# A change to a kernel

A Trainium2 kernel in raw Bass. Each change is traced through the code before it is run; then its result is given, and at the end why.

## The inputs

From the reference program:

~~~python
D_MODEL = 1024
BATCH = 1
SEQ = 512
DEPTH = 2
HEAD_DIM = 64
SB_HEADS = 4
MLA_HEADS = 4
RWKV_HEADS = 8
SB_WIDTH = SB_HEADS * HEAD_DIM
MLA_WIDTH = MLA_HEADS * HEAD_DIM
RWKV_WIDTH = RWKV_HEADS * HEAD_DIM
MIX_WIDTH = SB_WIDTH + MLA_WIDTH + RWKV_WIDTH
MLA_Q_LORA = 192
MLA_KV_LORA = 128
MLA_NOPE_DIM = 64
MLA_ROPE_DIM = 32
MLA_V_DIM = HEAD_DIM
ROPE_THETA = 10000.0
RWKV_DECAY_LORA = 64
RWKV_AAA_LORA = 64
RWKV_GATE_LORA = 128
RWKV_GN_EPS = 64e-5
SB_COLS = 3 * SB_WIDTH
MLA_COLS = MLA_Q_LORA + MLA_KV_LORA + MLA_ROPE_DIM
RWKV_COLS = 3 * RWKV_WIDTH + RWKV_DECAY_LORA + RWKV_AAA_LORA + RWKV_GATE_LORA
IN_COLS = SB_COLS + MLA_COLS + RWKV_COLS
D_FF = 2816
CONV_WIDTH = 3
Q_BLOCK = 128
LN_EPS = 1e-5
RMS_EPS = 1e-6
DEEPNORM_ALPHA = (2 * DEPTH) ** 0.25
DEEPNORM_BETA = (8 * DEPTH) ** -0.25
N_MIXERS = 2
N_LAYERS_A = (DEPTH + N_MIXERS - 1) // N_MIXERS
N_LAYERS_B = DEPTH // N_MIXERS
LRU_WIDTH = D_MODEL
LRU_HEADS = 4
CONV_WIDTH_2 = 4
LRU_C = 8.0
def setup_inputs(seed=0):
    out = dict(first_inputs(seed))
    for name, value in second_inputs(seed + 1).items():
        if name != "x":
            out[name + "_2"] = value
    return out
def setup_inputs(seed=0):
    import zlib
    import numpy as np
    out = dict(_drawn_inputs(seed))
    spreads = {}
    factors = {'mla_q_norm': 8.0,
     'mla_kv_norm': 8.0,
     'rwkv_w2': 8.0,
     'rwkv_a0': 7.211,
     'rwkv_k_k': 5.611,
     'rwkv_k_a': 4.78,
     'rwkv_gn_g': 8.0,
     'rwkv_gn_b': 8.0,
     'ffn_conv_b': 8.0,
     'norm_mix_g_2': 3.414,
     'lru_b_y_2': 8.0,
     'lru_b_in_2': 5.911,
     'lru_conv_b_2': 5.516,
     'lru_b_a_2': 8.0,
     'lru_b_x_2': 8.0,
     'lru_b_out_2': 22.199,
     'norm_ffn_g_2': 3.641,
     'pool_scale_2': 4.137}
    for name, (base, spread) in spreads.items():
        noise = np.random.default_rng([zlib.crc32(name.encode()), seed]).standard_normal(out[name].shape)
        drawn = base * np.exp(spread * noise) if base else spread * noise
        out[name] = __import__('jax').numpy.asarray(drawn.astype(out[name].dtype))
    for name, factor in factors.items():
        out[name] = (out[name] * factor).astype(out[name].dtype)
    return out
~~~

## The kernel

This version passes the check below. Parts that the changes do not touch are left out, as marked.

~~~python
from contextlib import ExitStack, contextmanager
import numpy as np
import concourse.bass as bass
from concourse import mybir
F32 = mybir.dt.float32
F32R = mybir.dt.float32r
I32 = mybir.dt.int32
ALU = mybir.AluOpType
ACT = mybir.ActivationFunctionType
AX_X = mybir.AxisListType.X
P = 128
S = 512
D = 1024
KT = D // P
# ... lines 15 to 32 left out
C_WO = 26
C_FFN = []
_s = C_WO + KT
# ... lines 36 to 40 left out
C_Y, C_IN, C_AX, C_OUT, C_F0 = 0, 8, 16, 20, 28
# ... lines 42 to 49 left out
class Place:
    def __init__(self, pair0, use0, special):
        self.pair0, self.use0, self.special = pair0, use0, special
    def chunk(self, s, i=0):
        return self.pair0 * 2 + s + i * 2
# ... lines 55 to 110 left out
class Chain:
# ... lines 112 to 119 left out
    def loop(self, count, calls):
        base, n = self.base, self.n
        with self.eng.Fori(0, count) as i:
# ... lines 123 to 126 left out
def build(nc, x_in, stream, mod_stream, vecs1, vecs2, consts, out):
    ctx = ExitStack()
    with ctx:
# ... lines 130 to 159 left out
        norm_sum = at("norm_sum", [P, S], krv_at)
        norm_sq = at("norm_sq", [P, S], krv_at + 2048)
        sq = at("sq", [P, 2, S], krv_at + 4096)
# ... lines 163 to 250 left out
        dbank = [ctx.enter_context(nc.psum_tensor(f"dense{i}", [P, S], F32)) for i in range(2)]
        aux = [ctx.enter_context(nc.psum_tensor(f"aux{i}", [P, S], F32)) for i in range(6)]
# ... lines 253 to 268 left out
        pe_chunk = sem("pe_chunk")
# ... lines 270 to 276 left out
        sq_ready, sums_tile, sums_pe = sem("sq_ready"), sem("sums_tile"), sem("sums_pe")
        var_ready, sd_ready, stat_ready, rows_pe = (sem("var_ready"), sem("sd_ready"),
                                                    sem("stat_ready"), sem("rows_pe"))
        n_mul, n_aff = sem("n_mul"), sem("n_aff")
# ... lines 281 to 341 left out
        def _(sp):
# ... lines 343 to 360 left out
            first = C_FFN[0][0]
            with sp.Fori(0, DEPTH) as layer:
                n0 = layer * LC + 2
                with sp.Fori(0, first // 2) as i:
# ... lines 365 to 367 left out
                with sp.Fori(0, MODS) as i:
                    for j in range(2):
                        load(n0 + first + i * 2 + j, j)
# ... lines 371 to 373 left out
                with sp.Fori(0, (LC - first) // 2 - MODS) as i:
                    for j in range(2):
                        load(n0 + first + 2 * MODS + i * 2 + j, j)
            with sp.Fori(0, LC2 // 2 - 1) as i:
# ... lines 378 to 384 left out
        def _(pe):
            def split_product(o, w, w_rows, k_rhs, first, last):
# ... lines 387 to 389 left out
                pe.matmul(o, a, h, start=first, stop=False)
                pe.matmul(o, a, l, start=False, stop=False)
                return pe.matmul(o, b, h, start=False, stop=last)
            def dense(pl, s, i, h, l, tiles=KT, tile_sem=None, tile_at=0, part=None):
                slot = s % 2
                pe.wait_ge(lo_done, pl.chunk(s, i) + 1)
# ... lines 396 to 401 left out
                if k == tiles - 1:
                    m.then_inc(pe_chunk, 1)
            def section(pl, s, count, h, l, tiles=KT, tile_sem=None, tile_at=0, extra=None,
                        late=None, part=None):
                for j in range(2):
                    dense(pl, s + j, 0, h, l, tiles, tile_sem if j == 0 else None, tile_at, part)
                    if late:
                        late(j)
                if count > 2:
                    with pe.Fori(1, count // 2) as i:
                        for j in range(2):
                            dense(pl, s + j, i, h, l, tiles)
                            if extra:
# ... lines 415 to 426 stand in the diff
                    for t in range(BLOCKS):
                        m = pe.matmul(aux[4 + n][:, t * P:(t + 1) * P],
                                      stat[:, 2 + n, t:t + 1].to_broadcast([P, P]),
                                      const("ident"), start=True, stop=True)
                m.then_inc(rows_pe, 1)
            def latent(L, pl):
                pe.wait_ge(in_landed, 32)
                pe.wait_ge(csq_ready, L + 1)
                pe.matmul(aux[0][:], const("ones"), csq[:, 0, :], start=True, stop=False)
                pe.matmul(aux[0][:], const("ones", slice(0, 64)), csq[0:64, 1, :],
                          start=False, stop=True)
                pe.matmul(aux[1][:], const("ones"), csq[:, 2, :], start=True, stop=True)\
                  .then_inc(c_ms, 1)
# ... lines 440 to 444 left out
                pe.wait_ge(lo_done, pl.chunk(C_UP + 1) + 1)
# ... lines 446 to 468 left out
                m.then_inc(pe_chunk, 2)
            def attention(L, pl):
# ... lines 471 to 508 left out
                def lora(n):
                    if n == 0:
                        pe.wait_ge(lo_done, pl.chunk(C_LORA) + 1)
                        pe.wait_ge(ll_ready, L * 2 + 2)
                    if n < 2:
                        pe.wait_ge(bank_free[n], pl.use(C_WO + n))
# ... lines 515 to 519 left out
                    split_product(dbank[n % 2][:], (slot, col), r, (xh[r, t, :], xl[r, t, :]),
                                  True, True).then_inc(lora_pe if n < 11 else pe_chunk, 1)
# ... lines 522 to 556 left out
            def recurrence_block(B, b, half):
# ... lines 558 to 561 left out
                for n, src in enumerate((Bh, K, V)):
                    for p in range(4):
                        m = pe.transpose(aux[n][:, p * P:(p + 1) * P], src[:, p, :],
# ... lines 565 to 608 left out
                for h in range(8):
                    pe.matmul(aux[0][:, h * 64:(h + 1) * 64], nT[:, 4 * (h % 2) + h // 2, :],
                              tV[:, h * 64:(h + 1) * 64], start=(h == 0), stop=False,
                              skip_group_check=True)
                for c in range(2):
# ... lines 614 to 616 left out
                    for p in range(4):
                        m = pe.matmul(aux[0][rows, p * P:(p + 1) * P], A[:, p, rows],
                                      s_in[:, p, :], start=False, stop=(p == 3),
                                      skip_group_check=True)
                    m.then_inc(u0_pe, 1)
                    for p in range(4):
                        cols = slice(p * P, (p + 1) * P)
                        pe.matmul(aux[2][:, cols], tK[rows, cols], tV[rows, cols],
                                  start=(p == 0), stop=False, skip_group_check=True)
# ... lines 626 to 633 left out
                    for p in range(4):
                        cols = slice(p * P, (p + 1) * P)
                        m = pe.matmul(aux[2][:, cols], tB[rows, cols], uu[rows, cols],
                                      start=False, stop=(p == 3), skip_group_check=True)
                    m.then_inc(s_pe, 1)
                for p in range(4):
# ... lines 640 to 642 left out
                    pe.matmul(o, uu[:, cols], lbT[:, p:p + 5:4, :], start=(p % 2 == 0),
                              stop=False, skip_group_check=True)
                    pe.matmul(o, tV[:, cols], lkT[:, p:p + 5:4, :], start=False, stop=False,
                              skip_group_check=True)
                    for c in range(2):
                        t = slice(64 * c, 64 * c + 64)
                        m = pe.matmul(o[:, :, t], st[:, (2 * half + c) % 4, p, :],
                                      R_now[:, p, t].unsqueeze(1).to_broadcast([P, 2, 64]),
                                      start=False, stop=(p % 2 == 1 and c == 1),
                                      skip_group_check=True)
                    if p % 2:
                        m.then_inc(y_pe, 1)
            def group_norm(L, pl):
                for q in range(2):
# ... lines 657 to 661 left out
                    dense(pl, C_WO + q, 0, xh, xl, part=range(4))
# ... lines 663 to 668 left out
            with pe.Fori(0, DEPTH) as L:
# ... lines 670 to 675 left out
                with pe.Fori(0, 2) as i:
# ... lines 677 to 679 left out
                section(pl, C_WO, KT, xh, xl, tile_sem=mixl_ready, tile_at=L * 8,
# ... lines 681 to 690 left out
                for g, tiles in enumerate(GROUPS1):
                    up, down = C_FFN[g]
# ... lines 693 to 695 left out
                    late = section(pl, down, KT, hidh, hidl, tiles, tile_sem=hidl_ready,
# ... lines 697 to 703 left out
            for h in range(4):
                pe.wait_ge(lo_done, pl.chunk(C_AX + h) + 1)
# ... lines 706 to 713 left out
                m.then_inc(pe_chunk, 1)
            section(pl, C_OUT, KT, xh, xl, tile_sem=xl_ready, tile_at=48)
            norm_sums(5, 6)
            H1 = H0 + 8
            def ffn2(c0, xl_at, hid_at):
                section(pl, c0, 8, xh, xl, tile_sem=xl_ready, tile_at=xl_at)
                section(pl, c0 + 8, 8, hidh, hidl, tile_sem=hidl_ready, tile_at=hid_at)
                with pe.Fori(1, GROUPS2) as g:
                    pg = Place(pl.pair0 + g * 8, [pl.use0[0] + g * 8, pl.use0[1] + g * 8],
                               pl.special)
                    with pe.Fori(0, 4) as i:
                        for j in range(2):
                            dense(pg, c0 + j, i, xh, xl)
                    for j in range(2):
                        dense(pg, c0 + 8 + j, 0, hidh, hidl, 8,
                              hidl_ready if j == 0 else None, hid_at + g * 8)
                    with pe.Fori(1, 4) as i:
                        for j in range(2):
                            dense(pg, c0 + 8 + j, i, hidh, hidl)
            ffn2(C_F0, 56, H1)
            norm_sums(6, 7)
            for c in range(2):
                pe.wait_ge(lo_done, pl.chunk(C_POOL + c) + 1)
# ... lines 737 to 744 left out
                m.then_inc(pe_chunk, 1)
            norm_sums(7, 8)
            ffn2(C_F1, 72, H1 + 32)
            norm_sums(8, 9)
        @block.scalar
        def _(act):
            chain = Chain(act, act_chain)
            def prepare(pl, s, i=0, lead=False):
                slot = s % 2
                act.wait_ge(w_landed[slot], pl.landed(s, i))
                if not lead:
                    act.wait_ge(pe_chunk, pl.chunk(s, i) - 1)
                act.activation(wh[:, slot].rearrange("p k m -> p (k m)"), raw[:, slot, :],
                               ACT.Copy).then_inc(hi_done, 1)
            def done(pl, s, i=0, more=True):
                if more:
# ... lines 761 to 770 stand in the diff
            def split_hi(dst, src):
                act.activation(dst, src, ACT.Copy).then_inc(xh_ready, 1)
            def layer_norm(k, g, b, then=None):
                norm_stats(k)
                for m in range(KT):
                    act.wait_ge(n_mul, 8 * k + m + 1)
                    act.activation(x[:, m, :], nt[:, m % 2, :], ACT.Identity,
                                   scale=vec(g, m), bias=vec(b, m)).then_inc(n_aff, 1)
# ... lines 779 to 787 stand in the diff
                if m in (0, 3):
                    prepare(place1(0), m % 2, 0, True)
            act.wait_ge(in_landed, 32)
            act.activation(cond[:], pv2[:, V2["c"]:V2["c"] + 8], ACT.Sigmoid)\
               .then_inc(cond_sig, 1)
            lam = pv2[:, V2["lam"]:V2["lam"] + 8]
            chain(act.activation(small[:, 0, :], lam, ACT.Abs))
            chain(act.activation(small[:, 0, :], small[:, 0, :], ACT.Exp, scale=-1.0))
            act.activation(small[:, 1, :], small[:, 0, :], ACT.Ln, bias=1.0).then_inc(lam_a, 1)
            def projections(L, pl):
                act.wait_ge(vecs_ready, L + 1)
                def keep_own(s, i, dst, col):
                    done(pl, s, i)
                    act.activation(dst, dbank[s % 2][:], ACT.Copy,
                                   scale=one_minus[:, bass.ds(col, 1)]).then_inc(shift_a, 1)
                for j in range(2):
                    keep_own(C_WAG + j, 0, wag[:, j, :], j)
                with act.Fori(0, 6) as i:
# ... lines 806 to 812 stand in the diff
                    done(pl, s)
                    act.activation(dst, dbank[s % 2][:], ACT.Copy)\
                       .then_inc(bank_free[s % 2], 1)
            def latent(L, pl):
                for s in (C_UP - 1, C_UP - 2):
                    act.wait_ge(bank_free[s % 2], pl.use(s) + 1)
                act.activation(csq[:, 0, :], cq[:, 0, :], ACT.Square)
                act.activation(csq[0:64, 1, :], cq[0:64, 1, :], ACT.Square)
                act.activation(csq[:, 2, :], ckv[:], ACT.Square).then_inc(csq_ready, 1)
                act.wait_ge(c_var, L + 1)
                act.activation(crs[:], crs[:], ACT.Ln).then_inc(c_sd, 1)
                act.wait_ge(c_sd, L * 2 + 1)
                act.activation(crs[:], crs[:], ACT.Exp, scale=-0.5).then_inc(c_sd, 1)
                act.wait_ge(vtok_pe, L + 1)
# ... lines 827 to 829 left out
                for n, (dst, src) in enumerate(((xh[:, 4, :], cq[:, 0, :]),
# ... lines 831 to 833 left out
                    act.activation(dst, src, ACT.Copy).then_inc(ch_ready, 1)
# ... lines 835 to 842 left out
                for s in (C_UP, C_UP + 1):
                    done(pl, s)
# ... lines 845 to 847 left out
            def attention(L, pl):
# ... lines 849 to 881 left out
                def lora_out(n):
                    p, src = n // 3, dbank[n % 2][:]
                    if n < 11:
                        act.wait_ge(lora_pe, L * 11 + n + 1)
                    else:
                        act.wait_ge(pe_chunk, pl.chunk(C_LORA) + 1)
                    if n % 3 == 0:
                        if p >= 2:
                            act.wait_ge(cum_ready, L * 4 + p - 1)
                        a = act.activation(decay[:, p % 2, :], src, ACT.Sigmoid,
                                           bias=vec("w0", p))
                    elif n % 3 == 1:
                        a = act.activation(aa[:, p, :], src, ACT.Sigmoid, bias=vec("a0", p))
                    else:
                        a = act.activation(gg[:, p, :], src, ACT.Copy)
                    a.then_inc(lora_read, 1)
                weights(0)
                for u in range(NU):
# ... lines 900 to 910 left out
                    if u == LORA_AT[-1] + 2:
                        done(pl, C_LORA)
# ... lines 913 to 926 left out
            def recurrence_block(B, b, last):
# ... lines 928 to 938 left out
                if not last:
# ... lines 940 to 944 left out
                if not last:
                    stage_block(b + 1, "A")
                for q in range(2):
                    act.wait_ge(y_pe, B * 2 + q + 1)
                    for g in range(2):
                        r = slice(64 * g, 64 * g + 64)
                        src = aux[3 + q][r, :].rearrange("q (p g t) -> q p g t", p=2, g=2)
                        a = act.activation(yy[r, 2 * q:2 * q + 2, bass.ts(b, P)],
                                           src[:, :, g, :], ACT.Copy)
                    a.then_inc(y_read, 1)
            def group_norm(L):
                for q in range(2):
                    for r in range(2):
                        k = L * 4 + 2 * q + r + 1
                        act.wait_ge(yc_ready, k)
                        act.activation(ysq[:, r, :], yc[:, r, :], ACT.Square)\
# ... lines 961 to 982 left out
            with act.Fori(0, DEPTH) as L:
                pl = place1(L)
                projections(L, pl)
                latent(L, pl)
                attention(L, pl)
                recurrence_inputs(L, pl)
                act.wait_ge(khat_ready, L + 1)
                act.wait_ge(rhat_ready, L + 1)
                stage_block(0, "KRV", False)
                act.wait_ge(bhat_ready, L + 1)
                stage_block(0, "B")
                act.wait_ge(hats_ready, L + 1)
                stage_block(0, "A")
                with act.Fori(0, BLOCKS - 1) as b:
# ... lines 997 to 1006 stand in the diff
                    with act.Fori(0, tiles) as i:
                        t = L * 22 + 8 * g + i
                        done(pl, up, i)
                        act.wait_ge(ua_zero, L + 1)
                        act.wait_ge(conv_done, t)
                        act.activation(ua[:, 2:S + 2], dbank[0][:], ACT.Copy)\
                           .then_inc(bank_free[0], 1)
                        act.wait_ge(conv_done, t + 1)
                        act.activation(gel[:], cv[:], ACT.Gelu, bias=vec("conv_b", 8 * g + i))\
# ... lines 1016 to 1026 stand in the diff
            act.wait_ge(n_aff, 32)
            def modulated(k, scale, bias, hi=True):
                act.wait_ge(fold_ready, 1)
                norm_stats(k)
                for m in range(KT):
                    act.wait_ge(n_mul, 8 * k + m + 1)
                    act.activation(nt[:, m % 2, :], nt[:, m % 2, :], ACT.Identity,
                                   scale=scale(m), bias=bias(m)).then_inc(n_aff, 1)
                    if hi:
                        act.wait_ge(n_aff, 8 * k + m + 1)
                        split_hi(xh[:, m, :], nt[:, m % 2, :])
            modulated(4, lambda m: small[:, 4, m:m + 1], lambda m: mod[:, 0, m:m + 1])
            with act.Fori(0, 4) as i:
                for j in range(2):
                    m = i * 2 + j
                    done(pl, C_Y + j, i)
                    act.activation(gate[:, m, :], dbank[j][:], ACT.Gelu_apprx_tanh,
                                   bias=vec2("b_y", m)).then_inc(bank_free[j], 1)
            with act.Fori(0, 4) as i:
                for j in range(2):
                    m = i * 2 + j
                    done(pl, C_IN + j, i)
# ... lines 1049 to 1054 left out
            def gates(h):
                done(pl, C_AX + h)
# ... lines 1057 to 1074 left out
                for t in range(2):
                    act.wait_ge(a_ready, 2 * h + t + 1)
                    act.wait_ge(m2_ready, 2 * h)
                    act.activation(nt[:, t, :], ga[:, o + t, :], ACT.Square)\
                       .then_inc(a2_ready, 1)
            def roots(h):
                o = 2 * (h % 2)
                for t in range(2):
                    act.wait_ge(m2_ready, 2 * h + t + 1)
                    act.activation(tb[o + t], tb[o + t], ACT.Sqrt).then_inc(m_ready, 1)
                for t in range(2):
                    act.wait_ge(h_ready, 2 * h + t + 1)
                    split_hi(xh[:, 2 * h + t, :], xc[:, 2 * h + t, :])
            gates(0)
            for h in range(1, 4):
                gates(h)
                roots(h - 1)
            roots(3)
            def gated_add(s, i, m, j, scale, bias, k):
# ... lines 1094 to 1107 stand in the diff
                def group(pg, h0, stats, end):
                    with act.Fori(0, 4) as i:
                        for j in range(2):
                            done(pg, c0 + j, i)
                            t = h0 + i * 2 + j
                            act.wait_ge(hf_ready, t)
                            act.activation(gel[:], dbank[j][:], ACT.Relu)\
                               .then_inc(bank_free[j], 1)
                            hidden_hi(hf_ready, t + 1, i * 2 + j, j)
                    def down(i, more):
# ... lines 1118 to 1127 stand in the diff
                g = GROUPS2 - 1
                group(Place(pl.pair0 + g * 8, [u + g * 8 for u in pl.use0], pl.special),
                      hid0 + g * 8, True, last)
            ffn2(C_F0, 5, 0, 0, False)
            norm_stats(6)
            def modulate(m):
                act.wait_ge(n_mul, 8 * 6 + m + 1)
                act.activation(nt[:, m % 2, :], nt[:, m % 2, :], ACT.Identity,
                               scale=small[:, 9, m:m + 1], bias=mod[:, 1, m:m + 1])\
                   .then_inc(n_aff, 1)
            modulate(0)
            for m in range(KT):
                if m + 1 < KT:
                    modulate(m + 1)
                act.wait_ge(pooled_ready, m + 1)
                split_hi(xh[:, m, :], hp[:, m % 2, :])
            for c in range(2):
                done(pl, C_POOL + c)
                for o in range(4):
                    m = 4 * c + o
                    if m >= 2:
                        act.wait_ge(y_add, 8 + m - 1)
# ... lines 1150 to 1157 stand in the diff
                act.wait_ge(n_mul, 8 * 8 + m + 1)
                act.activation(x[:, m, :], nt[:, m % 2, :], ACT.Copy,
                               scale=vec2("final_g", m)).then_inc(out_tile, 1)
        @block.vector
        def _(dve):
            chain = Chain(dve, dve_chain)
            tt, stt, ts = dve.tensor_tensor, dve.scalar_tensor_tensor, dve.tensor_scalar
            MUL, ADD, SUB = ALU.mult, ALU.add, ALU.subtract
            def prepare(n, slot):
                dve.wait_ge(hi_done, n + 1)
                tt(wl[:, slot].rearrange("p k m -> p (k m)"), raw[:, slot, :],
                   wh[:, slot].rearrange("p k m -> p (k m)").bitcast(F32), SUB)\
                    .then_inc(lo_done, 1)
            def done(pl, s, i=0, more=True):
                n = pl.chunk(s, i)
# ... lines 1173 to 1178 stand in the diff
                dve.wait_ge(sums_pe, k + 1)
                mean, ex2, var, inv = stat[:, 0, 0:4], stat[:, 0, 4:8], stat[:, 1, 0:4], \
                    stat[:, 2, 0:4]
                if centred:
                    chain(ts(stat[:, 0, :], aux[4][:, 0:8], 1.0 / D, None, MUL))
                    chain(stt(var, mean, -1.0, mean, MUL, MUL))
                    chain(tt(var, var, ex2, ADD))
                    ts(inv, var, 0.0, eps, ALU.max, ADD).then_inc(var_ready, 1)
                else:
                    ts(inv, aux[4][:, 4:8], 1.0 / D, eps, MUL, ADD).then_inc(var_ready, 1)
                dve.wait_ge(sd_ready, k + 1)
                if centred:
                    chain(dve.reciprocal(inv, inv))
                    stt(stat[:, 3, 0:4], mean, -1.0, inv, MUL, MUL).then_inc(stat_ready, 1)
# ... lines 1193 to 1195 left out
            def normal(m, centred):
                if centred:
                    chain(tt(nt[:, m % 2, :], x[:, m, :], aux[4][:], MUL))
                    tt(nt[:, m % 2, :], nt[:, m % 2, :], aux[5][:], ADD).then_inc(n_mul, 1)
                else:
                    tt(nt[:, m % 2, :], x[:, m, :], aux[4][:], MUL).then_inc(n_mul, 1)
            def norm_tiles(centred, xh_at, source):
                normal(0, centred)
                for m in range(KT):
                    if m + 1 < KT:
                        if m and not centred:
                            dve.wait_ge(xl_ready, xh_at + m)
                        normal(m + 1, centred)
                    dve.wait_ge(xh_ready, xh_at + m + 1)
                    low(xl[:, m, :], source(m), xh[:, m, :], xl_ready)
            for m in range(KT):
                dve.wait_ge(xh_ready, m + 1)
                low(xl[:, m, :], x[:, m, :], xh[:, m, :], xl_ready)
                if m in (0, 3):
                    prepare(m % 2, m % 2)
# ... lines 1216 to 1224 left out
            def projections(L, pl):
                dve.wait_ge(vecs_ready, L + 1)
                def add_previous(s, i, dst, col, k):
                    prepare(pl.chunk(s, i) + 2, s % 2)
# ... lines 1229 to 1234 left out
                with dve.Fori(0, 6) as i:
# ... lines 1236 to 1238 left out
                for s in range(C_SB, C_UP):
                    prepare(pl.chunk(s) + 2, s % 2)
# ... lines 1241 to 1244 left out
            def latent(L, pl):
# ... lines 1246 to 1259 left out
                for n, (r, t, src) in enumerate(((slice(0, P), 4, cq[:, 0, :]),
# ... lines 1261 to 1263 left out
                    low(xl[r, t, :], src, xh[r, t, :], cl_ready)
# ... lines 1265 to 1270 left out
                for s in (C_UP, C_UP + 1):
                    prepare(pl.chunk(s) + 2, s % 2)
            def attention(L, pl):
# ... lines 1274 to 1308 left out
                for u in range(NU):
# ... lines 1310 to 1328 left out
                    if u == LORA_AT[-1] + 3:
                        prepare(pl.chunk(C_LORA) + 2, C_LORA % 2)
# ... lines 1331 to 1350 left out
            def recurrence_block(B, half):
                def turn(dst, src, hs):
                    return dve.transpose(dst[:, hs, :].rearrange("p h t -> p (h t)"),
                                         src[:, hs, :].rearrange("p h t -> p (h t)"))
# ... lines 1355 to 1394 left out
            def group_norm(L):
                for q in range(2):
# ... lines 1397 to 1404 left out
                        dve.wait_ge(gv_pe, L * 4 + 2 * q + r + 1)
                        ts(ysq[:, r, :], aux[2 + r][:], 1.0 / HD, GN_EPS, MUL, ADD)\
                            .then_inc(gvar_ready, 1)
                    for r in range(2):
                        dve.wait_ge(gsd_ready, L * 6 + 3 * q + 3)
                        tt(yc[:, r, :], yc[:, r, :], ysq[:, r, :], MUL).then_inc(gn_mul, 1)
                    for r in range(2):
                        p = 2 * q + r
                        dve.wait_ge(gn_aff, L * 4 + p + 1)
                        chain(tt(yc[:, r, :], yc[:, r, :], bv[:, p, :], ADD))
                        tt(yc[:, r, :], yc[:, r, :], gg[:, p, :], MUL).then_inc(yf_ready, 1)
                    for r in range(2):
                        p = 2 * q + r
# ... lines 1418 to 1423 stand in the diff
                else:
                    tt(x[:, m, :], x[:, m, :], dbank[s % 2][:], ADD)\
                        .then_inc(bank_free[s % 2], 1)
            with chain.loop(DEPTH, PER["layer"]) as L:
                pl = place1(L)
                projections(L, pl)
                latent(L, pl)
                attention(L, pl)
                recurrence_inputs(L, pl)
                with dve.Fori(0, 2) as i:
                    for half in range(2):
                        recurrence_block(L * 4 + i * 2 + half, half)
# ... lines 1436 to 1443 stand in the diff
                    up, down = C_FFN[g]
                    def mod_times_cond(off, i, j):
                        if g == 2:
                            return
                        pairs = L * MODS + (g * MODS + off) // 2 + i
                        dve.wait_ge(mod_landed[j], (pairs + 1) * 16)
                        tt(mraw[:, j], mraw[:, j], cond[:].unsqueeze(2)
                           .to_broadcast([P, KT, P]), MUL).then_inc(mod_mul, 1)
                    with chain.loop(tiles, 2) as i:
                        t = L * 22 + 8 * g + i
                        mod_times_cond(0, i, 0)
                        done(pl, up, i)
                        dve.wait_ge(bank_free[0], pl.use(up, i) + 1)
                        dve.wait_ge(gel_ready, t)
                        m = i + 8 * g
                        chain(ts(cv[:], ua[:, 2:S + 2], vec("conv2", m), None, MUL))
                        chain(stt(cv[:], ua[:, 1:S + 1], vec("conv1", m), cv[:], MUL, ADD))
                        stt(cv[:], ua[:, 0:S], vec("conv0", m), cv[:], MUL, ADD)\
                            .then_inc(conv_done, 1)
                        mod_times_cond(0, i, 1)
                        done(pl, up + 1, i)
                        dve.wait_ge(gel_ready, t + 1)
                        tt(hf[:, 0, :], gel[:], dbank[1][:], MUL).then_inc(bank_free[1], 1)
                        dve.wait_ge(hidh_ready, t + 1)
                        low(hidl[:, i, :], hf[:, 0, :], hidh[:, i, :], hidl_ready)
# ... lines 1469 to 1476 stand in the diff
                norm_scale(L * 2 + 1, True, LN_EPS)
                norm_tiles(True, L * 16 + 16, lambda m: x[:, m, :])
            pl = PLACE2
            H0 = DEPTH * 22
            dve.wait_ge(mod_out, DEPTH)
            def fold(dst, l, at, gain):
                return stt(small[:, dst, :], mod[:, l, at:at + 8], 1.0, gain, ADD, MUL)
            def gain(name, l):
                return pv2[:, V2[name] + 8 * l:V2[name] + 8 * l + 8]
            fold(4, 0, 8, gain("mix_g", 0))
            fold(5, 0, 32, gain("ffn_g", 0))
            fold(9, 1, 8, gain("mix_g", 1))
            fold(10, 1, 32, gain("ffn_g", 1))
# ... lines 1490 to 1494 left out
            with dve.Fori(0, 4) as i:
                for j in range(2):
                    done(pl, C_Y + j, i)
            with chain.loop(4, 6) as i:
                for j in range(2):
                    m = i * 2 + j
                    done(pl, C_IN + j, i)
# ... lines 1502 to 1512 left out
            def one_minus_a2(h):
                done(pl, C_AX + h)
# ... lines 1515 to 1523 left out
                    dve.wait_ge(gx_ready, m + 1)
                    chain(tt(gx[:, o, :], gx[:, o, :], tb[o], MUL))
                    chain(dve.tensor_tensor_scan(xc[:, m, :], ga[:, o, :], gx[:, o, :], 0.0,
                                                 MUL, ADD))
                    tt(xc[:, m, :], xc[:, m, :], gate[:, m, :], MUL).then_inc(h_ready, 1)
                for t in range(2):
                    m = 2 * h + t
                    dve.wait_ge(xh_ready, 48 + m + 1)
                    low(xl[:, m, :], xc[:, m, :], xh[:, m, :], xl_ready)
            one_minus_a2(0)
            for h in range(1, 4):
                one_minus_a2(h)
                scan(h - 1)
            scan(3)
# ... lines 1538 to 1546 stand in the diff
                def group(pg, h0, end):
                    with dve.Fori(0, 4) as i:
                        for j in range(2):
                            t = h0 + i * 2 + j
                            done(pg, c0 + j, i)
                            dve.wait_ge(bank_free[j], pg.use(c0 + j, i) + 1)
                            tt(hf[:, j, :], gel[:], gel[:], MUL).then_inc(hf_ready, 1)
                            dve.wait_ge(hidh_ready, t + hidh0 + 1)
                            low(hidl[:, i * 2 + j, :], hf[:, j, :], hidh[:, i * 2 + j, :],
                                hidl_ready)
# ... lines 1557 to 1565 stand in the diff
                with dve.Fori(0, GROUPS2 - 1) as g:
                    group(Place(pl.pair0 + g * 8, [pl.use0[0] + g * 8, pl.use0[1] + g * 8],
                                pl.special), hid0 + g * 8, False)
                g = GROUPS2 - 1
                group(Place(pl.pair0 + g * 8, [u + g * 8 for u in pl.use0], pl.special),
                      hid0 + g * 8, last)
            ffn2(C_F0, 5, 0, 56, 0, H0 + 8, False)
            norm_scale(6, False, RMS_EPS)
            chain(dve.memset(cs[:, :, 0:16], 0.0))
            normal(0, False)
            def pooled(m):
                dve.wait_ge(window_ready, m + 1)
                stt(hp[:, m % 2, :], hp[:, m % 2, :], 1.0 / POOL_WINDOWS[m // 2],
                    nt[:, m % 2, :], MUL, SUB).then_inc(pooled_ready, 1)
# ... lines 1580 to 1595 left out
            for c in range(2):
                done(pl, C_POOL + c)
# ... lines 1598 to 1603 left out
            for m in range(KT):
                if m >= 2:
                    dve.wait_ge(out_tile, m - 1)
                normal(m, False)
        @block.gpsimd
        def _(pool):
            chain = Chain(pool, pool_chain, wait_apart)
            for n, s in enumerate((mod_red, mod_red, sums_tile, sums_tile)):
                pool.memset(small[:, 14, n:n + 1], 0.0).then_inc(s, 1)
            pool.wait_ge(in_landed, 32)
            def clear_sums(k, ready, value, centred=False):
                pool.wait_ge(sums_pe, k)
                wait_apart(pool, ready, value)
                if centred:
# ... lines 1618 to 1632 stand in the diff
                chain(pool.tensor_copy(pv[:], pv_next[:]))
                pool.tensor_scalar(one_minus[:, 0:14], pv[:, V1["mu"]:V1["mu"] + 14], -1.0, 1.0,
                                   ALU.mult, ALU.add)
                pool.tensor_scalar(one_minus[:, 14:18], pv[:, V1["k_a"]:V1["k_a"] + 4], -1.0, 1.0,
                                   ALU.mult, ALU.add).then_inc(vecs_ready, 1)
                wait_apart(pool, krot_ready, L + 1)
                for h in range(4):
                    t = pool.tensor_copy(kh[64:96, h, :], krot[64:96, :])
                t.then_inc(kh_rope, 1)
                pool.wait_ge(up_dve, L * 4 + 4)
                pool.wait_ge(up_act, L * 8 + 8)
                wait_apart(pool, kh_rope, L + 1)
                for p in range(4):
                    pool.tensor_scalar(kk[:, p, :], krv[:, p, :], vec("k_k", p), None, ALU.mult)
                pool.wait_ge(cum_ready, L * 4 + 4)
                wait_apart(pool, lora_read, L * 12 + 12)
                for p in range(4):
# ... lines 1650 to 1652 left out
                    chain(pool.tensor_scalar(b, aa[:, p, :], vec("k_a", p),
                                             one_minus[:, 14 + p:15 + p], ALU.mult, ALU.add))
# ... lines 1655 to 1682 left out
                with pool.Fori(1, BLOCKS) as b:
# ... lines 1684 to 1690 left out
                with chain.loop(MODS, 4) as i:
                    for j in range(2):
# ... lines 1693 to 1695 left out
                        chain(pool.tensor_tensor(w[:, 0:4], w[:, 0:4], w[:, 4:8], ALU.add))
                        chain(pool.tensor_tensor(w[:, 0:2], w[:, 0:2], w[:, 2:4], ALU.add))
                        pool.wait_ge(mod_pe, m)
                        pool.tensor_tensor(mred[:, j, :], w[:, 0], w[:, 1], ALU.add)\
# ... lines 1700 to 1702 left out
                clear_sums(L * 2 + 2, sums_pe, L * 2 + 2)
# ... lines 1704 to 1742 left out
def weight_stream(a):
    out = np.zeros((CHUNKS, P, CHUNK), np.float32)
    R0 = 768 + 352
    for l in range(DEPTH):
# ... lines 1747 to 1773 left out
        for m in range(KT):
            o[C_WO + m] = chunk_of(a["w_o"][l], slice(m * P, (m + 1) * P))
        up_w, down_w = a["ffn_w_up"][l], a["ffn_w_down"][l]
        for g, n in enumerate(GROUPS1):
            up, down = C_FFN[g]
# ... lines 1779 to 1782 left out
            for m in range(KT):
                o[down + m] = chunk_of(down_w, slice(m * P, (m + 1) * P), 8 * g * P, n)
    o = out[DEPTH * LC:]
    for m in range(KT):
# ... lines 1787 to 1789 left out
        o[C_OUT + m] = chunk_of(a["lru_w_out_2"][0], c)
    def square(w):
        return w.reshape(2, P, 2, P).transpose(1, 2, 0, 3).reshape(P, 512)
    for h in range(4):
        o[C_AX + h] = np.concatenate([square(a[n][0, h]) for n in ("lru_w_a_2", "lru_w_x_2")], 1)
    for c in range(2):
        o[C_POOL + c] = np.concatenate([square(a["pool_w_2"][0, 2 * c + g]) for g in range(2)], 1)
    for l, c0 in enumerate((C_F0, C_F1)):
        w1, w2 = a["ffn_w1_2"][l], a["ffn_w2_2"][l]
        for g in range(GROUPS2):
            for t in range(8):
                f = (8 * g + t) * P
                o[c0 + 16 * g + t] = chunk_of(w1, slice(f, f + P))
                o[c0 + 16 * g + 8 + t] = chunk_of(w2, slice(t * P, (t + 1) * P), 8 * g * P)
# ... lines 1804 to 1853 left out
~~~

## The check

Each version is built for the chip and then run in the instruction-level simulator with its race detector on. The run must end, and the outputs must be finite and agree with the reference within bounds. A version can fail by a data race, a semaphore race, a deadlock, NaN or inf, wrong values, a read of memory that it has not written, or a refusal by the build. The simulator fills memory that was never written with NaN and refuses most reads of bytes that still belong to an earlier tile. The race detector takes semaphore waits and drains, with what follows from them, as order. Queue order serves between TensorE's matmuls and transposes, except in the row-tile case below; on another engine it does not order a compute instruction's write after an earlier compute instruction's read, whatever the distance. It also counts as data races, when nothing orders them, two engines on one PSUM bank and 32-partition quadrant, reads included; two matmuls from different row tiles of one tiling mode into one bank and quadrant; and two Pool instructions in which different Q7 cores both read or both write the same 16 partitions, the cores being counted from each operand's start partition. A wait on an engine's compute instruction covers its earlier compute instructions. Most reads of SBUF or PSUM bytes last written under another tensor's name are refused, padding included.

## Change 1, to the kernel above

~~~diff
--- before.py
+++ after.py
@@ -415,12 +415,20 @@
                                 extra(i - 1, j)
                 return (lambda j: extra(count // 2 - 1, j)) if extra else None
             def norm_sums(k, s, centred=False):
-                pe.wait_ge(sums_tile, 8 * s + 10)
-                for n, src in ((0, norm_sum), (1, norm_sq))[0 if centred else 1:]:
+                parts = ((0, norm_sum[:], x[:, KT - 1, :]),
+                         (1, norm_sq[:], sq[:, 1, :]))[0 if centred else 1:]
+                def add(n, src, first, last):
                     for t in range(BLOCKS):
                         m = pe.matmul(aux[4][:, 4 * n + t:4 * n + t + 1],
                                       src[:, t * P:(t + 1) * P], const("ones", n=1),
-                                      start=True, stop=True)
+                                      start=first and t == 0, stop=last, skip_group_check=True)
+                    return m
+                pe.wait_ge(sums_tile, 7 * s + 9)
+                for n, most, _ in parts:
+                    add(n, most, n == parts[0][0], False)
+                pe.wait_ge(sq_ready, 8 * s + 8)
+                for n, _, tail in parts:
+                    m = add(n, tail, False, True)
                 m.then_inc(sums_pe, 1)
                 pe.wait_ge(stat_ready, k + 1)
                 for n in range(2 if centred else 1):
@@ -761,10 +769,15 @@
                     prepare(pl, s + 2, i)
                 else:
                     act.wait_ge(pe_chunk, pl.chunk(s, i) + 1)
-            def squares(pl, k, s, m, i=0, j=0):
+            def square(k, m):
+                if m == 1:
+                    act.wait_ge(sums_pe, k)
+                else:
+                    act.wait_ge(sums_tile, 7 * k + max(m + 1, 2))
+                act.activation(sq[:, m % 2, :], x[:, m, :], ACT.Square).then_inc(sq_ready, 1)
+            def squares(pl, k, s, m, i=0):
                 act.wait_ge(bank_free[s % 2], pl.use(s, i) + 1)
-                act.wait_ge(sums_tile, 8 * k + m + 1)
-                act.activation(sq[:, j, :], x[:, m, :], ACT.Square).then_inc(sq_ready, 1)
+                square(k, m)
             def norm_stats(k):
                 act.wait_ge(var_ready, k + 1)
                 act.activation(stat[:, 2, 0:4], stat[:, 2, 0:4], ACT.Sqrt).then_inc(sd_ready, 1)
@@ -779,9 +792,7 @@
                     act.wait_ge(n_aff, 8 * k + m + 1)
                     split_hi(xh[:, m, :], x[:, m, :])
                     if then is not None:
-                        act.wait_ge(sums_tile, 8 * then + m + 1)
-                        act.activation(sq[:, m % 2, :], x[:, m, :], ACT.Square)\
-                           .then_inc(sq_ready, 1)
+                        square(then, m)
             for m in range(KT):
                 act.wait_ge(x_landed[m // 2], 16)
                 split_hi(xh[:, m, :], x[:, m, :])
@@ -806,7 +817,7 @@
                     for j in range(2):
                         keep_own(C_KRV + j, i, krv[:, i * 2 + j, :], i * 2 + j + 2)
                 act.wait_ge(n_aff, L * 16)
-                act.wait_ge(sums_tile, L * 24 + 2)
+                act.wait_ge(sums_tile, L * 21 + 2)
                 for s, dst in zip(range(C_SB, C_UP), (sbq[:, 0, :], sbq[:, 1, :], sbk[:, 0, :],
                                                       sbk[:, 1, :], sbvT[:, 0, :], sbvT[:, 1, :],
                                                       cq[:, 0, :], cq[:, 1, :], ckv[:])):
@@ -997,10 +1008,10 @@
                     recurrence_block(L * 4 + b, b, False)
                 recurrence_block(L * 4 + BLOCKS - 1, BLOCKS - 1, True)
                 group_norm(L)
-                with act.Fori(0, KT // 2) as i:
+                for i in range(KT // 2):
                     for j in range(2):
                         done(pl, C_WO + j, i)
-                        squares(pl, L * 3, C_WO + j, i * 2 + j, i, j)
+                        squares(pl, L * 3, C_WO + j, i * 2 + j, i)
                 layer_norm(L * 2, "ln1_g", "ln1_b")
                 for g, tiles in enumerate(GROUPS1):
                     up, down = C_FFN[g]
@@ -1016,11 +1027,11 @@
                            .then_inc(gel_ready, 1)
                         done(pl, up + 1, i)
                         hidden_hi(bank_free[1], pl.use(up + 1, i) + 1, i, 0)
-                    with act.Fori(0, KT // 2) as i:
+                    for i in range(KT // 2):
                         for j in range(2):
                             done(pl, down + j, i)
                             if g == 2:
-                                squares(pl, L * 3 + 1, down + j, i * 2 + j, i, j)
+                                squares(pl, L * 3 + 1, down + j, i * 2 + j, i)
                 layer_norm(L * 2 + 1, "ln2_g", "ln2_b", L * 3 + 2)
             pl = PLACE2
             H0 = DEPTH * 22
@@ -1094,14 +1105,13 @@
                 done(pl, s, i)
                 act.activation(nt[:, j, :], dbank[j][:], ACT.Identity, scale=scale(m),
                                bias=bias(m)).then_inc(bank_free[j], 1)
-            with act.Fori(0, 4) as i:
+            for i in range(4):
                 for j in range(2):
                     m = i * 2 + j
                     gated_add(C_OUT + j, i, m, j, lambda m: mod[:, 0, bass.ds(16 + m, 1)],
                               lambda m: small[:, 8, bass.ds(m, 1)], 5)
                     act.wait_ge(y_add, m + 1)
-                    act.wait_ge(sums_tile, 8 * 6 + m + 1)
-                    act.activation(sq[:, j, :], x[:, m, :], ACT.Square).then_inc(sq_ready, 1)
+                    square(6, m)
             def ffn2(c0, k, lay, hid0, last):
                 modulated(k, lambda m: small[:, 5 if lay == 0 else 10, m:m + 1],
                           lambda m: mod[:, lay, 24 + m:25 + m])
@@ -1118,10 +1128,9 @@
                         for j in range(2):
                             done(pg, c0 + 8 + j, i, more)
                             if stats:
-                                squares(pg, k + 2, c0 + 8 + j, i * 2 + j, i, j)
-                    with act.Fori(0, 3) as i:
-                        down(i, True)
-                    down(3, not end)
+                                squares(pg, k + 2, c0 + 8 + j, i * 2 + j, i)
+                    for i in range(4):
+                        down(i, not end or i < 3)
                 with act.Fori(0, GROUPS2 - 1) as g:
                     group(Place(pl.pair0 + g * 8, [pl.use0[0] + g * 8, pl.use0[1] + g * 8],
                                 pl.special), hid0 + g * 8, False, False)
@@ -1150,8 +1159,7 @@
                     act.activation(nt[:, o % 2, :], aux[o][:], ACT.Copy,
                                    scale=small[:, 11, m:m + 1]).then_inc(ax_read, 1)
                     act.wait_ge(y_add, 8 + m + 1)
-                    act.wait_ge(sums_tile, 8 * 8 + m + 1)
-                    act.activation(sq[:, o % 2, :], x[:, m, :], ACT.Square).then_inc(sq_ready, 1)
+                    square(8, m)
             ffn2(C_F1, 7, 1, 32, True)
             norm_stats(8)
             for m in range(KT):
@@ -1173,6 +1181,9 @@
                 if more:
                     prepare(n + 2, s % 2)
                 dve.wait_ge(pe_chunk, n + 1)
+            def refill(pl, s, i=0, more=True):
+                if more:
+                    prepare(pl.chunk(s, i) + 2, s % 2)
             def low(dst, src, hi, ready):
                 tt(dst, src, hi.bitcast(F32), SUB).then_inc(ready, 1)
             def norm_scale(k, centred, eps):
@@ -1418,6 +1429,7 @@
                         dve.wait_ge(mixh_ready, L * 8 + 4 + p + 1)
                         low(xl[:, 4 + p, :], yc[:, r, :], xh[:, 4 + p, :], mixl_ready)
             def residual(pl, s, i, m, alpha):
+                dve.wait_ge(pe_chunk, pl.chunk(s, i) + 1)
                 if alpha:
                     stt(x[:, m, :], x[:, m, :], ALPHA, dbank[s % 2][:], MUL, ADD)\
                         .then_inc(bank_free[s % 2], 1)
@@ -1436,8 +1448,8 @@
                 group_norm(L)
                 with dve.Fori(0, 4) as i:
                     for j in range(2):
-                        done(pl, C_WO + j, i)
                         residual(pl, C_WO + j, i, i * 2 + j, True)
+                        refill(pl, C_WO + j, i)
                 norm_scale(L * 2, True, LN_EPS)
                 norm_tiles(True, L * 16 + 8, lambda m: x[:, m, :])
                 for g, tiles in enumerate(GROUPS1):
@@ -1469,8 +1481,8 @@
                     with dve.Fori(0, 4) as i:
                         for j in range(2):
                             mod_times_cond(16, i, j)
-                            done(pl, down + j, i)
                             residual(pl, down + j, i, i * 2 + j, g == 0)
+                            refill(pl, down + j, i)
                 dve.wait_ge(mod_pe, (L + 1) * 2 * MODS)
                 tt(mod[:, bass.ds(L, 1), :].rearrange("p l c -> p (l c)"), aux[0][:, 0:48],
                    pv2[:, bass.ds(V2["b_mod"] + L * 48, 48)], ADD).then_inc(mod_out, 1)
@@ -1538,9 +1550,9 @@
             with dve.Fori(0, 4) as i:
                 for j in range(2):
                     m = i * 2 + j
-                    done(pl, C_OUT + j, i)
                     dve.wait_ge(bank_free[j], pl.use(C_OUT + j, i) + 1)
                     tt(x[:, m, :], x[:, m, :], nt[:, j, :], ADD).then_inc(y_add, 1)
+                    refill(pl, C_OUT + j, i)
             def ffn2(c0, k, lay, xh_at, hid0, hidh0, last):
                 norm_scale(k, False, RMS_EPS)
                 norm_tiles(False, xh_at, lambda m: nt[:, m % 2, :])
@@ -1557,9 +1569,10 @@
                     def down(i, more):
                         for j in range(2):
                             m = i * 2 + j
-                            done(pg, c0 + 8 + j, i, more)
+                            dve.wait_ge(pe_chunk, pg.chunk(c0 + 8 + j, i) + 1)
                             stt(x[:, m, :], dbank[j][:], mod[:, lay, bass.ds(40 + m, 1)],
                                 x[:, m, :], MUL, ADD).then_inc(bank_free[j], 1)
+                            refill(pg, c0 + 8 + j, i, more)
                     with dve.Fori(0, 3) as i:
                         down(i, True)
                     down(3, not end)
@@ -1618,15 +1631,13 @@
                     pool.memset(norm_sum[:], 0.0)
                 chain(pool.memset(norm_sq[:], 0.0))
             def sum_tiles(s, centred=False):
-                with pool.Fori(0, 4) as i:
-                    for j in range(2):
-                        m = i * 2 + j
-                        pool.wait_ge(sq_ready, 8 * s + m + 1)
-                        pool.wait_ge(sums_tile, 8 * s + m + 2)
-                        if centred:
-                            pool.tensor_tensor(norm_sum[:], norm_sum[:], x[:, m, :], ALU.add)
-                        pool.tensor_tensor(norm_sq[:], norm_sq[:], sq[:, j, :], ALU.add)\
-                            .then_inc(sums_tile, 1)
+                for m in range(KT - 1):
+                    pool.wait_ge(sq_ready, 8 * s + m + 1)
+                    pool.wait_ge(sums_tile, 7 * s + m + 2)
+                    if centred:
+                        pool.tensor_tensor(norm_sum[:], norm_sum[:], x[:, m, :], ALU.add)
+                    pool.tensor_tensor(norm_sq[:], norm_sq[:], sq[:, m % 2, :], ALU.add)\
+                        .then_inc(sums_tile, 1)
             with chain.loop(DEPTH, PER["pool"]) as L:
                 pool.wait_ge(vecs_landed, 16 * (L + 1))
                 wait_apart(pool, n_aff, L * 16)
~~~

### Trace

1. The hunks in diff order.
 - PE `norm_sums`: Pool's partial sums go into `aux[4]` after `sums_tile` 7s+9. The tail (`x[:, 7]`, `sq[:, 1]`) goes in after `sq_ready` 8s+8, in one accumulation group.
 - ACT `square(k, m)`: new waits, with `sums_pe` at m=1 and `sums_tile` 7k+... elsewhere. `squares` loses `j`.
 - ACT `layer_norm`: calls `square(then, m)`.
 - ACT `projections`: 24L+2 becomes 21L+2.
 - ACT WO, down, C_OUT, second ffn and pool loops: several are unrolled in Python and all call `square`.
 - DVE: new `refill`. `residual`, the C_OUT add and `down` now wait on `pe_chunk` first and prepare the next chunk afterwards.
 - Pool `sum_tiles`: seven tiles instead of eight, unrolled, slot `m % 2`.

2. Count of `sums_tile`. Two memsets in Pool's opening loop give 2. Stage s then adds 7. Before tile m the value is 7s+2+m, which is Pool's own wait `7 * s + m + 2`. After m=6 it is 7s+9, the PE's wait. For s=0 that is 9, and for s=3 it is 30. In `projections`, the stages before layer L number 3L, so 21L+2 is the full count. The arithmetic agrees.

3. Are the PSUM bits right in `norm_sums`? Each output is [128, 1], so every matmul covers all four quadrants. Centred: n=0, t=0 has `start=True` and clears bank `aux[4]`. Columns 1 to 7 find clear bits and overwrite. The tail pass finds bits set and adds in all eight columns. Uncentred: only n=1 is in `parts`, `parts[0][0]` is 1, and its t=0 starts the group. DVE then reads columns 4 to 7 only. This matches the accumulate rule of the Trainium skill's PSUM page, so the sums are correct once inputs are ordered.

4. Are the tail inputs ready? For a residual stage, `squares` waits for `bank_free`, incremented by DVE's write of x[7], then squares it and raises `sq_ready`. The PE wait on 8s+8 covers both x[7] and sq[1]. Tile 7 is in slot 1, as the code reads. Pool no longer touches x[7]. This closes.

5. DVE refill order. For chunk n, `residual` waits `pe_chunk` n+1, adds, then `prepare(n+2)` waits `hi_done` n+3. ACT's `done` issues its own prepare of n+2 after `pe_chunk` n+1, before it waits for `bank_free`. Neither waits on the other in a circle. The `wl` slot is rewritten after the PE has finished chunk n. This closes too.

6. Slots of `sq` against their readers, with s as the stage number. m=0 writes slot 0, last read by Pool tile 6 of stage s-1, which brought `sums_tile` to 7s+2: the wait is 7s+max(1,2)=7s+2. m=2 waits 7s+3, which is tile 0. m=7 waits 7s+8, which is tile 5. m=1 reuses the slot that the PE's tail read in the earlier stage, and waits `sums_pe` at least `k`, where `k` is the stage number passed in. Is `sums_pe` counted by stages?

7. The calls that pass stages: `squares(pl, L * 3, ...)`, `squares(pl, L * 3 + 1, ...)`, and `layer_norm(L * 2 + 1, ..., L * 3 + 2)`. That is three stages per layer. The increment of `sums_pe` is one per `norm_sums`. DVE waits for it with `dve.wait_ge(sums_pe, k + 1)` where k is the norm number: `norm_scale(L * 2, ...)` and `norm_scale(L * 2 + 1, ...)`, two norms per layer. Pool's `clear_sums(L * 2 + 2, sums_pe, L * 2 + 2)` says the same: two increments per layer at that point. Later `norm_sums(5, 6)`, `(6, 7)`, `(7, 8)` and `(8, 9)` show stage number one above norm number. Stage 2, the one at the end of layer 0, is thus summed by Pool but has no norm of its own.

8. Run by hand.
 - Layer 0, stage 0, m=1: wait 0, passes. Norm 0 raises `sums_pe` to 1.
 - Stage 1, m=1: wait 1, passes. Norm 1 raises it to 2.
 - Stage 2, m=1, inside `layer_norm(1, ..., 2)`: wait 2, passes. Nobody sums stage 2 on the PE, so the value stays 2.
 - Layer 1, stage 3, m=0: `sums_tile` at least 23, reached when Pool's seven tiles of stage 2 are done (2+21=23).
 - Stage 3, m=1: `act.wait_ge(sums_pe, 3)`, with the value at 2.

9. Who could raise it to 3? `norm_sums` for norm 2, stage 3. It first waits `sums_tile` 30 and `sq_ready` 32. At that time ACT has issued 24+1=25 squares. Pool's tile m=1 waits `sq_ready` 26, so `sums_tile` stops at 24. The PE waits for 30, ACT for `sums_pe` 3, Pool for `sq_ready` 26. The PE calls for the in-layer norms are in left-out lines, but an extra increment for stage 2 would let `norm_scale(2)` pass its wait of 3 before its own sums exist, and the printed counts on DVE and Pool allow only two per layer. The cycle stands.

10. Another place: early writes to `aux[4]`. After layer 1, norm 3's `layer_norm` squares stage 5 tile by tile. Tile 6 needs `n_mul` 8·3+7 only, while DVE's `normal(7)` still reads `aux[4]` for tile 7. The PE's first part for norm 4 waits `sums_tile` 7·5+9=44, which tile 6 reaches. The old wait needed tile 8's square and so `normal(7)`. No printed line now orders that read before the matmul, a possible PSUM race on one bank. It lies after step 9's stop. In stages 0 and 1 the tiles follow DVE's residual adds, behind all earlier `normal` reads, so that hazard is absent there.

11. Remaining edits: the unrolled Python indices give plain ints to `bass.ds` and `pl.use`, which are legal slices. PE reads x and sq from SBUF in the same way that it read the norm tiles.

12. Weighing: the stage number is used where `sums_pe` counts norms, and the two part by one from layer 1 on. That stop is certain on every schedule and comes before the possible bank race of step 10. The forecast is a hang in layer 1, at the second square of the WO section, with ACT, Pool, PE and DVE all waiting.

Verdict before the run: it deadlocks (chance of passing: 3 in 100).

### Result

The version deadlocked.

~~~text
DeadlockException: Deadlock detected!
simulate(): machine quiescent with 7 timeline(s) still parked — deadlock:
  Core 0: DVE waits for ACT, ACT waits for PE, PE waits for DVE.
  The program has branches, so an instruction said to be still to come may never run.
  Core 0: DVE is stuck at I-8335 (TensorTensor, kernel.py:1176): hi_done (Sem109) is 132 and must be >= 133. ACT I-4673 (Activation, kernel.py:765) adds 1 on each pass of its loop, and ACT is stuck in that loop at I-5618; 109 more instructions would add to it.
  Core 0: ACT is stuck at I-5618 (Activation, kernel.py:777): sums_pe (Sem129) is 2 and must be >= 3. PE I-2022 (Matmult, kernel.py:422) adds 1 on each pass of its loop, and PE is stuck in that loop at I-1937; 6 more instructions would add to it.
  Core 0: PE is stuck at I-1937 (RegisterAlu, just before kernel.py:390): lo_done (Sem110) is 132 and must be >= 133. DVE I-7261 (TensorTensor, kernel.py:1176) adds 1 on each pass of its loop, and DVE is stuck in that loop at I-8335; 63 more instructions would add to it.
  Core 0: SP is stuck at I-10785 (FusedRegOps, just before kernel.py:357): lo_done (Sem110) is 132 and must be >= 133. DVE I-7261 (TensorTensor, kernel.py:1176) adds 1 on each pass of its loop, and DVE is stuck in that loop at I-8335; 63 more instructions would add to it.
  Core 0: PL is stuck at I-10366 (RegisterAlu, just before kernel.py:1638): sq_ready (Sem127) is 25 and must be >= 26. ACT I-5608 (Activation, kernel.py:777) adds 1 on each pass of its loop, and ACT is stuck in that loop at I-5618; 55 more instructions would add to it.
~~~

## Trying a fix

Steps 7 to 9 found it: `sums_pe` at 2 against 3 is ACT's wait in `square`, with `sq_ready` at 25 on Pool. `square` must wait for the norm count; from stage 3 on, every caller slips by one. Step 10's unordered `aux[4]` read needs a PE wait on `n_mul`.

~~~diff
--- before.py
+++ after.py
@@ -424,4 +424,5 @@
                                       start=first and t == 0, stop=last, skip_group_check=True)
                     return m
+                pe.wait_ge(n_mul, 8 * k)
                 pe.wait_ge(sums_tile, 7 * s + 9)
                 for n, most, _ in parts:
@@ -770,13 +771,13 @@
                 else:
                     act.wait_ge(pe_chunk, pl.chunk(s, i) + 1)
-            def square(k, m):
+            def square(k, norms, m):
                 if m == 1:
-                    act.wait_ge(sums_pe, k)
+                    act.wait_ge(sums_pe, norms)
                 else:
                     act.wait_ge(sums_tile, 7 * k + max(m + 1, 2))
                 act.activation(sq[:, m % 2, :], x[:, m, :], ACT.Square).then_inc(sq_ready, 1)
-            def squares(pl, k, s, m, i=0):
+            def squares(pl, k, norms, s, m, i=0):
                 act.wait_ge(bank_free[s % 2], pl.use(s, i) + 1)
-                square(k, m)
+                square(k, norms, m)
             def norm_stats(k):
                 act.wait_ge(var_ready, k + 1)
@@ -793,5 +794,5 @@
                     split_hi(xh[:, m, :], x[:, m, :])
                     if then is not None:
-                        square(then, m)
+                        square(then, k + 1, m)
             for m in range(KT):
                 act.wait_ge(x_landed[m // 2], 16)
@@ -1012,5 +1013,5 @@
                     for j in range(2):
                         done(pl, C_WO + j, i)
-                        squares(pl, L * 3, C_WO + j, i * 2 + j, i)
+                        squares(pl, L * 3, L * 2, C_WO + j, i * 2 + j, i)
                 layer_norm(L * 2, "ln1_g", "ln1_b")
                 for g, tiles in enumerate(GROUPS1):
@@ -1032,5 +1033,5 @@
                             done(pl, down + j, i)
                             if g == 2:
-                                squares(pl, L * 3 + 1, down + j, i * 2 + j, i)
+                                squares(pl, L * 3 + 1, L * 2 + 1, down + j, i * 2 + j, i)
                 layer_norm(L * 2 + 1, "ln2_g", "ln2_b", L * 3 + 2)
             pl = PLACE2
@@ -1112,5 +1113,5 @@
                               lambda m: small[:, 8, bass.ds(m, 1)], 5)
                     act.wait_ge(y_add, m + 1)
-                    square(6, m)
+                    square(6, 5, m)
             def ffn2(c0, k, lay, hid0, last):
                 modulated(k, lambda m: small[:, 5 if lay == 0 else 10, m:m + 1],
@@ -1129,5 +1130,5 @@
                             done(pg, c0 + 8 + j, i, more)
                             if stats:
-                                squares(pg, k + 2, c0 + 8 + j, i * 2 + j, i)
+                                squares(pg, k + 2, k + 1, c0 + 8 + j, i * 2 + j, i)
                     for i in range(4):
                         down(i, not end or i < 3)
@@ -1160,5 +1161,5 @@
                                    scale=small[:, 11, m:m + 1]).then_inc(ax_read, 1)
                     act.wait_ge(y_add, 8 + m + 1)
-                    square(8, m)
+                    square(8, 7, m)
             ffn2(C_F1, 7, 1, 32, True)
             norm_stats(8)
~~~

The second square of stage 3 now waits for `sums_pe` 2, which is already reached, and stages 6 to 9 wait for 5 to 8. The PE's wait for `n_mul` 8k asks only for the previous norm's eight tiles, so it closes no circle, and the `aux[4]` read is ordered. Counts of `sums_tile` in left-out Pool lines and the shared storage of `sq` remain the risk; a pass is more likely than not. Chance of passing: 80 in 100.

The patched version passed the check.

The run confirms that the patched version, not run on a chip, passes the check. Counting norms in `square` cures the fault and keeps the seven-tile sums, the PE's tail and the early residual adds. `pe.wait_ge(n_mul, 8 * k)` makes the PE's first part wait until the previous norm's tiles are made. The PE's `norm_sums` calls for norms 0 to 4 are in left-out lines, so for those norms the fit of `8 * k` rests on the run and not on the print. No run tested that line alone, so the race of step 10 is not proven.

## Why change 1 failed

A wait whose count cannot be reached without later work of the waiting engine never passes; the message and the code give the rule. Before the change, Pool read all eight tiles of `sq`, and for a free slot ACT waited only on `sums_tile`, counted by stage like the squares. At stage 3 slot 1 is safe after `sums_pe` 2: the PE reads no tail of stage 2, and ACT's wait before that stage's last square already covered Pool's last read of the slot. A chip would hang too, as the count is unreachable there as well; not run.

The trace in hindsight. Steps 7 and 8 decided it: two norms against three stages, and `act.wait_ge(sums_pe, 3)` with the value at 2.

Step 9 is false in "the PE waits for 30": the PE had not reached `norm_sums`. It was in the WO section, at `lo_done` 132 against 133, for want of ACT's prepare. The 30 would come later.

Step 1 is false for the C_OUT add: it lost `done` and now waits only on `bank_free`, not on `pe_chunk`. ACT raises that `bank_free` after its own `pe_chunk` wait, so the order holds and the verdict is not touched. Step 10's "tile 8's square" should read tile 7, the eighth tile.

Step 6 is false for stage 3 in "the slot that the PE's tail read in the earlier stage": stage 2 has no norm, so no tail of it is read.

Step 9 also rested on left-out PE norm calls; the value 2 settles that doubt.

Step 10's bank race was never reached without the new wait. The patched version orders the read with `pe.wait_ge(n_mul, 8 * k)`, which is 32 for norm 4.

To carry over. When a new wait reuses an index from one semaphore on another, write down what each semaphore counts per loop trip and compare the two on the second trip, since both agree on the first here.
